# A change to a kernel

A Trainium2 kernel in raw Bass. Each change is traced through the code before it is run; then its result is given, and at the end why.

## The inputs

From the reference program:

~~~python
D_MODEL = 1024
BATCH = 1
SEQ = 512
DEPTH = 1
DEC_BATCH = 8
DEC_SEQ = 1
PAST_LEN = 2048
PAGE_SIZE = 128
DA_HEADS = D_MODEL // 256
DA_QK = 64
DA_V = 2 * DA_QK
DA_QCOLS = DA_HEADS * 2 * DA_QK
DA_COLS = 2 * DA_QCOLS + DA_HEADS * DA_V
DA_SCALE = DA_QK ** -0.5
RW_DIM = D_MODEL // 2
RW_HEAD = 64
RW_HEADS = RW_DIM // RW_HEAD
RW_W_LORA = 64
RW_A_LORA = 64
RW_G_LORA = 128
RW_PROJ = 3 * RW_DIM + RW_W_LORA + RW_A_LORA + RW_G_LORA
RW_GN_EPS = 64e-5
IN_COLS = DA_COLS + RW_PROJ
MIX_WIDTH = DA_HEADS * DA_V + RW_DIM
D_FF = ((8 * D_MODEL // 3 + 127) // 128) * 128
ROPE_THETA = 10000.0
QBLOCK = 128
ALPHA = (2 * DEPTH) ** 0.25
BETA = (8 * DEPTH) ** -0.25
LN_EPS = 1e-5
NEG = -1e30
kernel_name = 'hymba_diffattn_rwkv7_macaron_deepnorm_step'
~~~

The reference program's inputs, by name, type and shape:

~~~text
x_prompt: float32 [1, 512, 1024]
x_sample: float32 [8, 1, 1024]
cache_k: float32 [1, 160, 128, 4, 128]
cache_v: float32 [1, 160, 128, 4, 128]
state_wkv: float32 [1, 8, 8, 64, 64]
state_shift: float32 [1, 8, 1, 1792]
page_table: int32 [8, 16]
ffa_w_gu: float32 [1, 1024, 5632]
ffa_w_down: float32 [1, 2816, 1024]
ffb_w_gu: float32 [1, 1024, 5632]
ffb_w_down: float32 [1, 2816, 1024]
ln1_g: float32 [1, 1024]
ln1_b: float32 [1, 1024]
ln2_g: float32 [1, 1024]
ln2_b: float32 [1, 1024]
ln3_g: float32 [1, 1024]
ln3_b: float32 [1, 1024]
w_in: float32 [1, 1024, 3328]
w_out: float32 [1, 1024, 1024]
da_lq1: float32 [1, 64]
da_lk1: float32 [1, 64]
da_lq2: float32 [1, 64]
da_lk2: float32 [1, 64]
da_subln_g: float32 [1, 128]
rw_mu: float32 [1, 1792]
rw_w0: float32 [1, 512]
rw_w2: float32 [1, 64, 512]
rw_a0: float32 [1, 512]
rw_a2: float32 [1, 64, 512]
rw_g2: float32 [1, 128, 512]
rw_k_k: float32 [1, 512]
rw_k_a: float32 [1, 512]
rw_r_k: float32 [1, 8, 64]
rw_lnx_g: float32 [1, 512]
rw_lnx_b: float32 [1, 512]
~~~

## The kernel

This version passes the check below. Parts that the changes do not touch are left out, as marked.

~~~python
import math
import numpy as np
import concourse.bass as bass
from concourse import mybir
from contextlib import ExitStack
P = 128
D_MODEL, SEQ, DEC = 1024, 512, 8
TOK = SEQ + DEC
HALF = TOK // 2
DC = D_MODEL // P
D_FF = 2816
FC = D_FF // P
# ... lines 13 to 44 left out
class Product:
    def __init__(self, body, times, before=None):
        self.body, self.times = body, times
# ... lines 48 to 54 left out
        self.slabs = 2 * len(body)
# ... lines 56 to 61 left out
    def slab(self, i, k):
        return i * self.slabs + (2 * self.block0 + k)
    def slot(self, k):
        return (2 * self.block0 + k) % 4
    def set_uses(self, i, k):
        s = self.body[k // 2][2][k % 2]
        begun = sum(blk[3] for blk in self.body[:k // 2 + 1] if s in blk[2])
        return i * self.used[s] + (self.used0[s] + begun - 1)
PAIR_BODY = [(0, DC, (0, 1), True, True), (0, DC, (2, 3), True, True)]
IN_BODY = [(0, DC, (0, 1), True, True), (0, DC, (0, 1), True, True)]
DOWN_BODY = [(sum(DOWN_K[:r]), DOWN_K[r], sets, r == 0, r == 3) for sets in ((0, 1), (2, 3)) for r in range(4)]
def wait_from_one(eng, sem, value):
    if not isinstance(value, int) or value > 0:
        eng.wait_ge(sem, value)
def layer(nc, x_in, gu_a, down_a, w_in, w_out, gu_b, down_b, consts, vecs, lams, lora, g2,
# ... lines 77 to 85 left out
    outp = Product(PAIR_BODY[::-1], 2, inp_tail)
# ... lines 87 to 91 left out
    with ctx:
        def sb(name, shape, dt=f32, to=ctx):
            return to.enter_context(nc.sbuf_tensor(name, shape, dt))
        def sem(name):
            return ctx.enter_context(nc.semaphore(name))
        acc = [ctx.enter_context(nc.psum_tensor(f"acc{n}", [P, 2, 512], f32)) for n in range(4)]
        trunk = ExitStack()
        XH = sb("x_hi", [P, DC, TOK], f32r, trunk)
        XL = sb("x_lo", [P, DC, TOK], f32r, trunk)
        RAW = [sb(f"weights_raw{n}", [P, DC, 2 * P], f32, trunk) for n in range(2)]
        WH = [sb(f"weights_hi{n}", [P, DC, P], f32r, trunk) for n in range(4)]
        WL = [sb(f"weights_lo{n}", [P, DC, P], f32r, trunk) for n in range(4)]
# ... lines 104 to 122 left out
        Y = sb("y_sum", [P, DC, TOK])
        SCR = sb("scratch", [P, 6, TOK])
        VEC = sb("feature_vectors", [P, NVEC])
        MEAN = sb("mean_weights", [P, P])
# ... lines 127 to 129 left out
        HH = sb("hidden_hi", [P, FC, TOK], f32r, ffn)
        HL = sb("hidden_lo", [P, FC, TOK], f32r, ffn)
# ... lines 132 to 164 left out
        GS = (SCR[:, 2, :], SCR[:, 3, :])
        GROUP_STAT = SCR[:, 5, 0:HALF]
        ZERO = SCR[:, 4, 0:P]
        sems = {}
        def g(name):
            if name not in sems:
                sems[name] = sem(name)
            return sems[name]
        raw_ready = [sem(f"raw_ready{n}") for n in range(2)]
        split_hi, split_lo, slab_used = sem("split_hi"), sem("split_lo"), sem("slab_used")
        acc_free = [sem(f"acc_free{n}") for n in range(4)]
# ... lines 176 to 178 left out
        x_hi, x_ready = sem("x_hi_done"), sem("x_ready")
        gated, hidden, h_hi, h_ready = sem("gated"), sem("hidden"), sem("h_hi"), sem("h_ready")
        y_ready = sem("y_ready")
        squared, var_done, std_done, rstd_done, scaled = (
            sem(n) for n in ("squared", "var_done", "std_done", "rstd_done", "scaled"))
        stored = sem("stored")
        proj_ready = sem("proj_ready")
        def halves(t):
            return t.rearrange("p (a n) -> p a n", a=2)
        def accv(s):
            return acc[s][:, :, 0:HALF]
        def load_weights(sp, pr, i, src):
            for b, (k0, nk, _, _, _) in enumerate(pr.body):
                wait_from_one(sp, split_lo, 2 * (pr.block(i, b) - 1))
                slot = pr.raw_slot(b)
                sp.dma_start(RAW[slot][:, 0:nk, :], src(i, b)).then_inc(raw_ready[slot], 16)
        HALVES = [RAW[0][:, 4 * n:4 * n + 4, :].rearrange("p k (a n) -> p (k a) n", n=P) for n in range(2)]
        def first_low(dve, k):
            dve.wait_ge(split_hi, k + 1)
            nc.vector.tensor_tensor(WL[k][:, :, :], HALVES[k], WH[k][:, :, :].bitcast(f32), ALU.subtract).then_inc(split_lo, 1)
        def split_high(act, pr, i, k):
            b = k // 2
            nk, slot = pr.body[b][1], pr.raw_slot(b)
            act.wait_ge(raw_ready[slot], pr.raw_count(i, b))
            wait_from_one(act, slab_used, pr.slab(i, k) - 3)
            nc.scalar.activation(WH[pr.slot(k)][:, 0:nk, :], RAW[slot][:, 0:nk, P * (k % 2):P * (k % 2) + P],
                                 ACT.Copy).then_inc(split_hi, 1)
        def split_low(dve, pr, i, k):
            b = k // 2
            nk, slot = pr.body[b][1], pr.raw_slot(b)
# ... lines 209 to 215 stand in the diff
            if begins:
# ... lines 217 to 222 stand in the diff
                    for a in range(2):
                        mm = nc.tensor.matmul(acc[s][:, a, 0:HALF], w[slot][:, t, :],
                                              x[:, k0 + t, HALF * a:HALF * a + HALF],
# ... lines 226 to 233 stand in the diff
                s, slot = sets[b % 2], pr.slot(b)
                if k not in seen:
                    seen[k] = 0
                    pe.wait_ge(split_lo, pr.slab(i, b) + 1)
                    wait_from_one(pe, acc_free[s], pr.set_uses(i, b))
                if t not in order:
                    order.append(t)
                    pe.wait_ge(ready[0], ready[1] + len(order))
                seen[k] += 1
                for m, (w, x) in enumerate(((WH, hi), (WH, lo), (WL, hi))):
                    for a in range(2):
                        mm = nc.tensor.matmul(acc[s][:, a, 0:HALF], w[slot][:, t, :], x[:, t, HALF * a:HALF * a + HALF],
                                              start=seen[k] == 1 and m == 0, stop=seen[k] == nk and m == 2)
                if seen[k] == nk:
                    mm.then_inc(slab_used, 1)
        def woven(count, order, alone):
            shared = [(k, t) for t in order[:-alone] for k in range(count)]
            return shared + [(k, t) for k in range(count) for t in order[-alone:]]
        def multiply(pe, pr, i, hi, lo, ready=None, order=None):
            for k in range(pr.slabs):
                multiply_slab(pe, pr, i, k, hi, lo, ready, order)
        def gate_up_scalar(act, pr, u, i, ahead, ahead_i):
            for k in range(4):
                split_high(act, ahead, ahead_i, k)
                if k < 2:
                    act.wait_ge(slab_used, pr.slab(i - 1, k) + 1)
                    wait_from_one(act, hidden, 2 * (i - 2) + k + 1 + u * FC)
                    nc.scalar.activation(halves(SCR[:, k, :]), accv(k), ACT.Silu).then_inc(acc_free[k], 1)
                if k >= 2:
                    act.wait_ge(hidden, 2 * (i - 1) + k - 1 + u * FC)
                    nc.scalar.activation(HH[:, bass.ds(2 * (i - 1) + k - 2, 1), :], SCR[:, k:k + 1, :],
                                         ACT.Copy).then_inc(h_hi, 1)
        def gate_up_vector(dve, pr, u, i, ahead, ahead_i):
            for k in range(4):
                split_low(dve, ahead, ahead_i, k)
                if k >= 2:
                    c = 2 * (i - 1) + k - 2
                    dve.wait_ge(acc_free[k - 2], pr.set_uses(i - 1, k - 2) + 1)
                    dve.wait_ge(slab_used, pr.slab(i - 1, k) + 1)
                    dve.tensor_tensor(halves(SCR[:, k, :]), halves(SCR[:, k - 2, :]), accv(k),
                                      ALU.mult).then_inc(hidden, 1)
                    dve.wait_ge(h_hi, c + 1 + u * FC)
                    dve.tensor_tensor(HL[:, bass.ds(c, 1), :], SCR[:, k:k + 1, :],
                                      HH[:, bass.ds(c, 1), :].bitcast(f32), ALU.subtract).then_inc(acc_free[k], 1)
        def residual(dve, pr, i, k, c, coef):
            s = pr.body[k // 2][2][k % 2]
            dve.wait_ge(slab_used, pr.slab(i, k) + 1)
            chunk = halves(Y[:, bass.ds(c, 1), :].rearrange("p a n -> p (a n)"))
            xh = halves(XH[:, bass.ds(c, 1), :].rearrange("p a n -> p (a n)").bitcast(f32))
            xl = halves(XL[:, bass.ds(c, 1), :].rearrange("p a n -> p (a n)").bitcast(f32))
            nc.vector.scalar_tensor_tensor(out=chunk, in0=xh, scalar=coef, in1=accv(s), op0=ALU.mult,
                                           op1=ALU.add).then_inc(acc_free[s], 1)
            dve.wait_ge(acc_free[s], pr.set_uses(i, k) + 1)
            nc.vector.scalar_tensor_tensor(out=chunk, in0=xl, scalar=coef, in1=chunk, op0=ALU.mult,
                                           op1=ALU.add).then_inc(y_ready, 1)
        NORMED = (dn_a, outp, dn_b)
        def set_of(n, s):
            return (s + 2) % 4 if n == 1 else s
        QUART = TOK // 4
        def last_slab(n, c):
            return c - 4 if n == 1 else (6, 7, 14, 15)[c - 4]
# ... lines 295 to 300 stand in the diff
            else:
                eng.wait_ge(acc_free[last_set(n, c)], NORMED[n].set_uses(1, last_slab(n, c)) + 1)
        def folded(m):
            return SCR[:, 1, QUART * m:QUART * m + QUART]
        def folded_mean_tensor(out, x, start, stop):
            for q in range(4):
                mm = nc.tensor.matmul(out[32 * q:32 * q + 32, 0:QUART], MEAN[:, 0:32], x[:, QUART * q:QUART * q + QUART],
# ... lines 308 to 316 stand in the diff
            act.wait_ge(g("first_mean"), n + 1)
# ... lines 318 to 324 stand in the diff
            dve_then(dve, nc.vector.scalar_tensor_tensor(out=Y[:, c, :], in0=XH[:, c, :].bitcast(f32), scalar=coef, in1=SCR[:, 0, :],
                                                         op0=ALU.mult, op1=ALU.subtract))
            nc.vector.scalar_tensor_tensor(out=Y[:, c, :], in0=XL[:, c, :].bitcast(f32), scalar=coef, in1=Y[:, c, :],
                                           op0=ALU.mult, op1=ALU.add).then_inc(g("late_based"), 1)
        def late_centre_vector(dve, n, c):
            dve.wait_ge(slab_used, NORMED[n].slab(1, last_slab(n, c)) + 1)
            dve.wait_ge(g("late_based"), 4 * n + c - 3)
            s = last_set(n, c)
            nc.vector.tensor_tensor(halves(Y[:, c, :]), accv(s), halves(Y[:, c, :]), ALU.add).then_inc(acc_free[s], 1)
        def square_scalar(act, n, c):
            centred(act, n, c)
            if c >= 4:
                act.wait_ge(var_done, DC * n + c - 3)
            nc.scalar.activation(SCR[:, 1 + c % 4, :], Y[:, c, :], ACT.Square).then_inc(squared, 1)
        def variance_tensor(pe, n, c):
            if c == 0:
                centred(pe, n, 4)
            pe.wait_ge(squared, DC * n + c + 1)
            folded_mean_tensor(acc[set_of(n, 0)][:, 0, :], SCR[:, 1 + c % 4, :], c == 0, c == DC - 1).then_inc(var_done, 1)
        def down_tensor(pe, pr, n):
            for k in range(pr.slabs):
                if k == 6:
                    for s in (2, 3):
                        pe.wait_ge(acc_free[s], pr.used0[s])
                multiply_slab(pe, pr, 0, k, HH, HL)
# ... lines 350 to 356 stand in the diff
                    for c in range(2 * k - 20, 2 * k - 18):
# ... lines 358 to 364 stand in the diff
            for k in range(pr.slabs):
                split_high(act, pr, 1, k)
                if k == 6:
                    first_mean_scalar(act, n)
                if k in (9, 10, 11, 12):
                    square_scalar(act, n, k - 9)
                if k in (14, 15):
                    square_scalar(act, n, k - 10)
            if following:
                for k in range(3):
                    split_high(act, following, 0, k)
            square_scalar(act, n, 6)
        def down_vector(dve, pr, n, following=None):
            for k in range(4, pr.slabs):
                split_low(dve, pr, 0, k)
                if k in (10, 11):
                    residual(dve, pr, 0, k - 4, k - 10, 2 * ALPHA)
            for k in range(pr.slabs):
                split_low(dve, pr, 1, k)
                if k in (2, 3):
                    residual(dve, pr, 0, k + 12, k, 2 * ALPHA)
# ... lines 386 to 396 left out
            if following:
                for k in range(2):
                    split_low(dve, following, 0, k)
            late_centre_vector(dve, n, 6)
            if following:
                split_low(dve, following, 0, 2)
        def out_tensor(pe, pr, n, hi, lo):
# ... lines 404 to 417 stand in the diff
            first_mean_scalar(act, n)
            split_high(act, following, 0, 0)
            for c in range(4):
                square_scalar(act, n, c)
            for k in range(1, 3):
                split_high(act, following, 0, k)
            for c in range(4, 7):
# ... lines 425 to 436 stand in the diff
            for m in (2, 3):
                dve.wait_ge(g(f"lo_restored{m}"), 16)
            base_vector(dve, n, 4, coef)
            late_centre_vector(dve, n, 4)
            split_low(dve, following, 0, 1)
            base_vector(dve, n, 5, coef)
            late_centre_vector(dve, n, 5)
            base_vector(dve, n, 6, coef)
# ... lines 445 to 458 stand in the diff
                    pick = VEC[:, V_PICK + q:V_PICK + q + 1].broadcast_to([P, P])
# ... lines 460 to 482 stand in the diff
                pool.wait_ge(g("shift_out"), n + 1)
                for c in POOL_SHIFTS:
                    pool.tensor_tensor(Y[:, c, :], Y[:, c, :], SCR[:, 0, :], ALU.subtract).then_inc(g("shifted_pool"), 1)
        POOL_SHIFTS = (2, 4, 6)
# ... lines 487 to 492 stand in the diff
            act.wait_ge(g("shift_spread"), n + 1)
            nc.scalar.activation(halves(SCR[:, 0, :]), accv(set_of(n, 1)), ACT.Copy).then_inc(g("shift_out"), 1)
            for c in range(DC):
                act.wait_ge(scaled, DC * n + c + 1)
                bias = VEC[:, V_LN + (2 * n + 1) * DC + c:V_LN + (2 * n + 1) * DC + c + 1]
                nc.scalar.activation(XH[:, c, :] if following else Y[:, c, :], Y[:, c, :], ACT.Identity, bias=bias).then_inc(x_hi, 1)
# ... lines 499 to 505 stand in the diff
            nc.vector.tensor_tensor(Y[:, c, :], Y[:, c, :], SCR[:, 0, :], ALU.subtract).then_inc(g("shift_taken"), 1)
        def last_norm_vector(dve, n):
            late_centre_vector(dve, n, DC - 1)
            dve.wait_ge(g("shift_squared"), n + 1)
            dve.wait_ge(var_done, DC * n + DC)
            nc.vector.tensor_tensor(folded(1), acc[0][:, 0, 0:QUART], folded(0), ALU.subtract).then_inc(g("variance"), 1)
# ... lines 512 to 517 left out
            for c in range(DC):
# ... lines 519 to 525 left out
                nc.vector.scalar_tensor_tensor(out=halves(Y[:, c, :]), in0=halves(Y[:, c, :]), scalar=VEC[:, gain:gain + 1],
                                               in1=accv(2), op0=ALU.mult, op1=ALU.mult).then_inc(scaled, 1)
                if c in mine and mine.index(c) + 2 < len(mine):
                    shift_sub_last(dve, mine[mine.index(c) + 2])
        def shift_sub_last(dve, c):
            nc.vector.tensor_tensor(halves(Y[:, c, :]), halves(Y[:, c, :]), accv(1), ALU.subtract).then_inc(g("shift_taken"), 1)
        def norm_vector(dve, n, following=None):
            late_centre_vector(dve, n, DC - 1)
            dve.wait_ge(g("shift_squared"), n + 1)
            dve.wait_ge(var_done, DC * n + DC)
            nc.vector.tensor_tensor(folded(1), acc[set_of(n, 0)][:, 0, 0:QUART], folded(0), ALU.subtract).then_inc(g("variance"), 1)
            dve.wait_ge(std_done, n + 1)
            nc.vector.reciprocal(folded(3), folded(2)).then_inc(rstd_done, 1)
            shift_sub_vector(dve, n, 0)
            for c in range(DC):
                dve.wait_ge(g("inverse_spread") if c == 0 else g("inverse_out"), 2 * n + 1 if c == 0 else n + 1)
                dve.wait_ge(g("shift_taken"), DC * n + c + 1)
                gain = V_LN + 2 * n * DC + c
                nc.vector.scalar_tensor_tensor(out=halves(Y[:, c, :]), in0=halves(Y[:, c, :]), scalar=VEC[:, gain:gain + 1],
                                               in1=halves(SCR[:, 5, :]) if c else accv(set_of(n, 2)), op0=ALU.mult,
# ... lines 546 to 557 stand in the diff
            nc.vector.scalar_tensor_tensor(out=XL[:, c, :], in0=Y[:, c, :], scalar=VEC[:, b:b + 1],
                                           in1=XH[:, c, :].bitcast(f32), op0=ALU.add,
                                           op1=ALU.subtract).then_inc(x_ready, 1)
        def gate_up(step, eng, pr, u, following):
            step(eng, pr, u, 1, pr, 1)
            with eng.Fori(2, pr.times) as i:
                step(eng, pr, u, i, pr, i)
            step(eng, pr, u, pr.times, following, 0)
# ... lines 566 to 572 stand in the diff
                multiply(pe, pr, i, XH, XL)
        class Chain:
            def __init__(self, eng, sem):
                self.eng, self.sem, self.n = eng, sem, 0
            def __call__(self, ins):
                self.n += 1
                ins.then_inc(self.sem, 1)
                self.eng.wait_ge(self.sem, self.n)
        links = {}
        def chain(eng, name, ins):
            if name not in links:
                links[name] = Chain(eng, g(name))
            links[name](ins)
        def dve_then(dve, ins):
            chain(dve, "dve_links", ins)
# ... lines 588 to 597 left out
        def bank(n):
            return acc[n // 2][:, n % 2, :]
# ... lines 600 to 602 left out
        def projected(eng):
            for s in range(2):
                eng.wait_ge(acc_free[s], outp.used0[s])
# ... lines 606 to 610 left out
        def slab_of(j):
            if j < 4:
                return inp_head, 0, j
            return (inp, j // 4 - 1, j % 4) if j < 4 * inp.times + 4 else (inp_tail, 0, j % 4)
        def slab_set(j):
            pr, i, k = slab_of(j)
            return pr.body[k // 2][2][k % 2]
        def slab_drains(j):
            pr, i, k = slab_of(j)
            return pr.set_uses(i, k) + 1
        def projected_chunk(eng, c):
            j = CHUNK.index(c)
            eng.wait_ge(acc_free[slab_set(j)], slab_drains(j))
        def was_shifted(eng, c):
            eng.wait_ge(g("shifted"), SHIFTED.index(c) + 1)
# ... lines 626 to 629 left out
        def ring_order():
            jobs = []
            def add(name, reader, banks=1):
                jobs.append((name, reader, banks))
# ... lines 634 to 732 left out
        begun = {"pe": 0, "v": 0, "s": 0}
        def was_taken(eng, name):
            eng.wait_ge(g("bank_read_" + READER[name]), READS[name])
        def full(eng, name):
            eng.wait_ge(g("bank_full"), JOB_AT[name] + 1)
# ... lines 738 to 798 left out
        def decay_gate_scalar(act, i):
# ... lines 800 to 802 left out
            nc.scalar.activation(halves(LW), accv(2), ACT.Sigmoid, bias=pv(i, 0)).then_inc(g("decay_read"), 1)
        def rate_gate_scalar(act, i):
            act.wait_ge(g("lora_done"), 2 * i + 2)
            nc.scalar.activation(halves(AG), accv(2), ACT.Sigmoid, bias=pv(i, 1)).then_inc(g("rate_read"), 1)
        def gates_scalar(act, i, w, a):
            act.wait_ge(g("step_columns"), i)
            nc.scalar.activation(halves(LW), w, ACT.Sigmoid, bias=pv(i, 0)).then_inc(g("bank_read_s"), 1)
            nc.scalar.activation(halves(AG), a, ACT.Sigmoid, bias=pv(i, 1)).then_inc(g("bank_read_s"), 1)
# ... lines 811 to 857 left out
        def keys_inverse_vector(dve, i):
            was_taken(dve, ("keys", i))
            dve_then(dve, nc.vector.tensor_scalar(KN[:, 0:HALF], KN[:, 0:HALF], 1e-12, None, ALU.max))
            nc.vector.reciprocal(KN[:, 0:HALF], KN[:, 0:HALF]).then_inc(g("keys_inverse"), 1)
        def keys_taken_vector(dve, i):
            name = ("inv_keys", i)
            take(dve, name)
            was_read(nc.vector.scalar_tensor_tensor(out=halves(KN), in0=halves(pj(16 + i)), scalar=pv(i, 2), in1=wide(name),
# ... lines 866 to 876 left out
        def keys_vector(dve, i):
            dve.wait_ge(g("keys_normed"), i + 1)
            then = lambda ins: dve_then(dve, ins)
# ... lines 880 to 897 left out
        def swap_pair(n):
            return acc[3] if n in (0, 2, 4) else acc[2]
# ... lines 900 to 910 left out
        def rope_vector(dve, n):
# ... lines 912 to 915 left out
            nc.vector.tensor_tensor(halves(Y[:, 4, :]), swap_pair(n)[:, :, 0:HALF], halves(SIN), ALU.mult).then_inc(g("rope_sin"), 1)
# ... lines 917 to 919 left out
        def drain_scalar(act, j):
            pr, i, k = slab_of(j)
            s, c = slab_set(j), CHUNK[j]
            act.wait_ge(slab_used, pr.slab(i, k) + 1)
            if c < 12:
                nc.scalar.activation(halves(pj(c)), accv(s), ACT.Copy, scale=SCALE if c < DA_HEADS else 1.0)\
                    .then_inc(acc_free[s], 1)
            else:
                act.wait_ge(g("vectors_set"), 1)
                nc.scalar.activation(halves(pj(c)), accv(s), ACT.Copy, scale=KEPT[:, c - 12:c - 11])
                nc.scalar.activation(SHROWS[:, c - 12, :], acc[s][:, 1, HALF - DEC - 1:HALF], ACT.Copy).then_inc(g("dblock"), 1)
        def shift_vector(dve, j):
            s, c = slab_set(j), CHUNK[j]
            mu, out, raw = VEC[:, V_MU + c - 12:V_MU + c - 11], pj(c), acc[s]
            dve.wait_ge(g("dblock"), SHIFTED.index(c) + 1)
            for o, b, w in ((1, 0, HALF - 1), (HALF + 1, 1, SEQ - HALF - 1)):
                nc.vector.scalar_tensor_tensor(out=out[:, o:o + w], in0=raw[:, b, 0:w], scalar=mu, in1=out[:, o:o + w],
                                               op0=ALU.mult, op1=ALU.add)
            nc.vector.scalar_tensor_tensor(out=out[:, HALF:HALF + 1], in0=raw[:, 0, HALF - 1:HALF], scalar=mu,
                                           in1=out[:, HALF:HALF + 1], op0=ALU.mult, op1=ALU.add).then_inc(acc_free[s], 1)
            nc.vector.tensor_tensor(out[:, SEQ:TOK], out[:, SEQ:TOK], SHIFT[:, c - 12, :], ALU.add).then_inc(g("shifted"), 1)
        def vectors_vector(dve):
            then = lambda ins: dve_then(dve, ins)
# ... lines 943 to 953 left out
            dve.wait_ge(g("lam_exps"), 1)
            then(nc.vector.tensor_tensor(LAM[:, 0:1], LAM[:, 3:4], LAM[:, 2:3], ALU.subtract))
            then(nc.vector.tensor_scalar(LAM[:, 4:5], LAM[:, 0:1], -LAM_INIT, None, ALU.add))
        def input_tensor(pe):
            pe_groups = 0
            for j in range(N_IN):
# ... lines 960 to 966 stand in the diff
                    pe.wait_ge(acc_free[2], inp.used0[2])
                    pe.wait_ge(acc_free[3], inp.used0[3])
                    pe.wait_ge(g("consts_in"), 16)
                if 4 <= j < 12:
                    swap_tensor(pe, j - 4)
                if j in (12, 18):
# ... lines 973 to 982 left out
                if j in (15, 21):
                    pe.wait_ge(g("keys_squared"), j // 21 + 1)
                    pe.wait_ge(g("rate_read"), j // 21 + 1)
                    summed_tensor(acc[2], const(C_HEAD), KN).then_inc(g("keys_summed"), 1)
# ... lines 987 to 993 left out
        def input_scalar(act):
            for j in range(N_IN):
                if j + 4 < N_IN:
                    split_high(act, *slab_of(j + 4))
# ... lines 998 to 1012 left out
                if j in (15, 21):
                    act.wait_ge(g("keys_summed"), j // 21 + 1)
                    nc.scalar.activation(halves(KN), accv(2), ACT.Sqrt).then_inc(g("keys_normed"), 1)
# ... lines 1016 to 1021 left out
        def input_vector(dve):
            for j in range(N_IN):
                if j + 4 < N_IN:
                    split_low(dve, *slab_of(j + 4))
# ... lines 1026 to 1056 left out
        def page(k, n):
            slot = page_slot(k)
            if slot < RING_GROUPS:
                return PG[slot][:, n, :]
            return (PROJ[:, (0, 1, 4, 5)[n], 0:SEQ] if slot == RING_GROUPS else
# ... lines 1062 to 1118 left out
        def decode_sums_vector(dve):
            then = lambda ins: dve_then(dve, ins)
            dve.wait_ge(g("d_exp"), 2)
            dve.wait_ge(g("late_in"), 16)
            then(nc.vector.tensor_tensor(SM[:, 2:3], SM[:, 2:3], SM[:, 7:8], ALU.add))
            then(nc.vector.tensor_tensor(SM[:, 2:3], SM[:, 2:3], SM[:, 13:14], ALU.add))
            then(nc.vector.reciprocal(SM[:, 3:4], SM[:, 2:3]))
            then(nc.vector.tensor_scalar(SM[:, 4:5], late(L_SIGN + 1, 1), LAM[:, 4:5], late(L_SIGN, 1), ALU.mult, ALU.add))
            then(nc.vector.tensor_tensor(SM[:, 5:6], SM[:, 3:4], SM[:, 4:5], ALU.mult))
            then(nc.vector.tensor_scalar(CW[:, :], late(L_ROWS, 64), SM[:, 5:6], None, ALU.mult))
            nc.vector.tensor_scalar(WO[:, :], CW[:, :], SM[:, 7:8], None, ALU.mult).then_inc(g("d_columns"), 1)
# ... lines 1130 to 1135 left out
        def decode_weights_tensor(pe, r):
# ... lines 1137 to 1147 left out
            nc.tensor.matmul(bank(DECODE_BANK)[:, 0:64], MEAN[:, :], WO[:, :], start=True, stop=True).then_inc(g("own_spread"), 1)
# ... lines 1149 to 1177 left out
        def decode_own_vector(dve):
# ... lines 1179 to 1182 left out
            for s in range(2):
                ins = nc.vector.tensor_tensor(out[:, :, :, s], new[:, :, :, s], own[:, :, :, s, s], ALU.mult)
# ... lines 1185 to 1274 left out
        def attention_max_vector(dve, t, a, b):
            if logits_at(t, a, b):
                i, qt = logits_at(t, a, b)
                dve.wait_ge(g("logits"), 4 * i + qt + 1)
                nc.vector.reduce_max(small(qt, 0, 2), acc[2][:, :, 0:P * (qt + 1)], AX.X, negate=True).then_inc(g("max_neg"), 1)
# ... lines 1280 to 1563 left out
        def last_tensor(pe):
            begun = ([], {})
# ... lines 1566 to 1667 left out
        def states_out(eng, two):
            for i in two:
                eng.wait_ge(g("step_state"), i + 1)
                eng.dma_start(wkv_s_out[i, :, :], ST[i % 2][:, :]).then_inc(g("states_out"), 16)
                was_taken(eng, ("S", NCH - 1, i))
                eng.dma_start(wkv_out[i, :, :], state(i, NCH)).then_inc(g("states_out"), 16)
# ... lines 1674 to 1769 left out
        def step_out_vector(dve, i):
            name = ("step2", i)
            take(dve, name)
            ins = nc.vector.tensor_tensor(by_request(VB), by_request(one(name)), UNIT, ALU.mult)
# ... lines 1774 to 1778 left out
        def bonus_terms_vector(dve, i):
            dve.wait_ge(g("r_weighted"), i + 1)
            dve.wait_ge(g("step_read"), i + 1)
            nc.vector.scalar_tensor_tensor(out=pj(12 + i), in0=pj(12 + i), scalar=pv(i, 4), in1=pj(16 + i), op0=ALU.mult,
                                           op1=ALU.mult).then_inc(g("bonus_terms"), 1)
# ... lines 1784 to 1786 left out
        def bonus_vector(dve, i):
            name = ("bonus", i)
            take(dve, name)
            was_read(nc.vector.tensor_tensor(halves(pj(20 + i)), wide(name), halves(pj(20 + i)), ALU.mult), name)
# ... lines 1791 to 1793 left out
        def finish_vector(dve, i):
            u = i % 2
            take(dve, ("inv", i))
            was_read(nc.vector.scalar_tensor_tensor(out=halves(OT[u][:, :]), in0=halves(OT[u][:, :]), scalar=pv(i, 5),
# ... lines 1798 to 1802 left out
        def gate_vector(dve, i):
            u, name = i % 2, ("gate", i)
            dve.wait_ge(g("group_scaled"), i + 1)
            if i >= 2:
                was_taken(dve, name)
                nc.vector.tensor_tensor(Y[:, 4 + i, :], OT[u][:, :], SCR[:, i - 2, :], ALU.mult).then_inc(g("late_gated"), 1)
                return
            take(dve, name)
            was_read(nc.vector.tensor_tensor(halves(Y[:, 4 + i, :]), halves(OT[u][:, :]), wide(name), ALU.mult), name)
# ... lines 1812 to 1830 left out
        def levels_vector(dve, two, before, nxt):
            a, b = two
            for l in range(N_LEVELS):
# ... lines 1834 to 1841 left out
                for n, i in enumerate(two):
# ... lines 1843 to 1857 left out
                if l == 3:
                    step_out_vector(dve, a)
                    bonus_terms_vector(dve, a)
# ... lines 1861 to 1885 left out
        def chain_vector(dve, two, nxt):
            a, b = two
            for n in range(1, NCH):
# ... lines 1889 to 1892 left out
                        was_taken(dve, ("D", i))
                    if n == NCH - 1 and i >= 2:
                        dve.wait_ge(g("states_out"), 2 * 32)
                    was_read(nc.vector.scalar_tensor_tensor(out=state(i, n + 1), in0=one(name)[:, 0:CH], scalar=GAIN[:, i, n:n + 1],
                                                            in1=DG[i % 2][:, CH * n:CH * n + CH], op0=ALU.mult, op1=ALU.add), name)
                if nxt and n == 1:
# ... lines 1899 to 1910 stand in the diff
                            mixed_low(dve, i + 1, ML.chunks[4 + i], Y[:, 4 + i, :], MH.chunks[4 + i])
                    if n in (5, 6):
                        bonus_vector(dve, n - 3)
                    if n in (2, 3, 5, 6):
                        rms_inverse_vector(dve, (2, 3, 5, 6).index(n))
            if nxt:
# ... lines 1917 to 1937 left out
        def last_vector(dve):
            for c in range(1, DA_HEADS):
                rms_scale_vector(dve, c)
            for k in range(2):
                split_low(dve, outp, 0, k)
# ... lines 1943 to 1947 left out
            split_low(dve, outp, 0, 2)
            finish_vector(dve, 2)
            finish_vector(dve, 3)
            split_low(dve, outp, 0, 3)
# ... lines 1952 to 1955 left out
        RMS = SCR[:, 4, 0:SEQ]
        RMS_SQUARES = [SCR[:, n, 0:SEQ] for n in (2, 3, 4, 5)]
# ... lines 1958 to 1965 left out
        def rms_tensor(pe):
            for i in range(DA_HEADS):
                pe.wait_ge(g("m_squared"), i + 1)
                for q in range(4):
                    mm = nc.tensor.matmul(bank(RMS_BANK)[32 * q:32 * q + 32, P * i:P * i + P], MEAN[:, 0:32],
# ... lines 1971 to 1998 left out
        def request_squares_tensor(pe):
# ... lines 2000 to 2002 left out
            ring_full(nc.tensor.matmul(one(name)[:, 0:32], MEAN[:, :], SM8[:, :], start=True, stop=True))
        def request_scale_vector(dve):
            was_taken(dve, ("request_squares", 0))
            dve_then(dve, nc.vector.reciprocal(SM8[:, :], SM8[:, :]))
# ... lines 2007 to 2019 left out
        def mixed_low(dve, n, out, src, high, done=1):
            dve.wait_ge(g("mix_hi"), n)
            ins = nc.vector.tensor_tensor(out, src, high.bitcast(f32), ALU.subtract)
# ... lines 2023 to 2026 left out
        def _(sp):
# ... lines 2028 to 2055 left out
            def input_block(n):
                pr, i, k = slab_of(2 * n)
                wait_from_one(sp, split_lo, 2 * (pr.block(i, k // 2) - 1))
                slot = pr.raw_slot(k // 2)
                sp.dma_start(RAW[slot][:, :, :], w_in[ORDER[n][0] // 2, :, :].rearrange("p (k n) -> p k n", n=2 * P))\
                    .then_inc(raw_ready[slot], 16)
            first = gu_a[0, :, :].rearrange("p (s k n) -> p s k n", s=2, k=DC)
            sp.dma_start(HALVES[0], first[:, 0, :, :]).then_inc(g("first_raw"), 16)
            sp.wait_ge(x_loaded[2], 16)
            sp.dma_start(HALVES[1], first[:, 1, :, :]).then_inc(raw_ready[0], 16)
# ... lines 2066 to 2073 left out
            sp.wait_ge(slab_used, 2 * inp_head.block0)
# ... lines 2075 to 2081 left out
            sp.wait_ge(x_ready, 2 * DC)
# ... lines 2083 to 2085 left out
            sp.dma_start(hi_dram, XH[:, :, :].bitcast(f32)).then_inc(g("spilled"), 16)
            input_block(5)
            sp.dma_start(lo_dram, XL[:, :, :].bitcast(f32)).then_inc(g("spilled"), 16)
# ... lines 2089 to 2118 left out
            sp.dma_start(XH[:, :, :].bitcast(f32), hi_dram).then_inc(g("hi_restored"), 16)
            for b in range(2):
                wait_from_one(sp, split_lo, 2 * (outp.block(1, b) - 1))
                slot = outp.raw_slot(b)
                sp.dma_start(RAW[slot][:, :, :], by_pair(w_out)(1, b)).then_inc(raw_ready[slot], 16)
# ... lines 2124 to 2126 left out
                for m in (0, 1) if b == 0 else (2, 3):
                    sp.dma_start(XL[:, 2 * m:2 * m + 2, :].bitcast(f32), lo_dram[:, 2 * m:2 * m + 2, :]).then_inc(g(f"lo_restored{m}"), 16)
# ... lines 2129 to 2131 left out
            for c in range(DC):
                sp.wait_ge(x_hi, 3 * DC + c + 1)
# ... lines 2134 to 2136 left out
        def _(pool):
            pool.memset(MEAN[:, :], 1.0 / D_MODEL).then_inc(consts_set, 1)
# ... lines 2139 to 2147 left out
        def _(act):
            for n, (c0, c1) in enumerate(X_PARTS):
                act.dma_start(Y[:, c0:c1, :], x_in[:, c0:c1, :]).then_inc(x_loaded[n], 16)
            act.wait_ge(consts_set, 6)
            nc.scalar.activation(EPS[:, 5:6], EPS[:, 0:1], ACT.Copy)
            for c in range(DC):
# ... lines 2154 to 2156 left out
                nc.scalar.activation(XH[:, c, :], Y[:, c, :], ACT.Copy).then_inc(x_hi, 1)
                if c == 0:
                    act.wait_ge(g("first_raw"), 16)
                    nc.scalar.activation(WH[0][:, :, :], HALVES[0], ACT.Copy).then_inc(split_hi, 1)
            act.wait_ge(raw_ready[0], 16)
            nc.scalar.activation(WH[1][:, :, :], HALVES[1], ACT.Copy).then_inc(split_hi, 1)
# ... lines 2163 to 2178 left out
        def _(dve):
            for c in range(DC):
                dve.wait_ge(x_hi, c + 1)
                nc.vector.tensor_tensor(XL[:, c, :], Y[:, c, :], XH[:, c, :].bitcast(f32),
                                        ALU.subtract).then_inc(x_ready, 1)
# ... lines 2184 to 2294 left out
~~~

## The check

Each version is built for the chip and then run in the instruction-level simulator with its race detector on. The run must end, and the outputs must be finite and agree with the reference within bounds. A version can fail by a data race, a semaphore race, a deadlock, NaN or inf, wrong values, a read of memory that it has not written, or a refusal by the build. The simulator fills memory that was never written with NaN and refuses most reads of bytes that still belong to an earlier tile.

## Change 1, to the kernel above

~~~diff
--- before.py
+++ after.py
@@ -209,7 +209,7 @@
             dve.wait_ge(split_hi, pr.slab(i, k) + 1)
             nc.vector.tensor_tensor(WL[pr.slot(k)][:, 0:nk, :], RAW[slot][:, 0:nk, P * (k % 2):P * (k % 2) + P],
                                     WH[pr.slot(k)][:, 0:nk, :].bitcast(f32), ALU.subtract).then_inc(split_lo, 1)
-        def multiply_slab(pe, pr, i, k, hi, lo, ready=None, order=None):
+        def multiply_slab(pe, pr, i, k, hi, lo, ready=None, order=None, inside=None):
             k0, nk, sets, begins, ends = pr.body[k // 2]
             s, slot = sets[k % 2], pr.slot(k)
             pe.wait_ge(split_lo, pr.slab(i, k) + 1)
@@ -217,6 +217,8 @@
                 wait_from_one(pe, acc_free[s], pr.set_uses(i, k))
             tiles = order if order and k == 0 else list(range(nk))
             for t in tiles:
+                if inside and t == tiles[-1]:
+                    inside()
                 if ready and k == 0:
                     pe.wait_ge(ready[0], ready[1] + tiles.index(t) + 1)
                 for n, (w, x) in enumerate(((WH, hi), (WH, lo), (WL, hi))):
@@ -226,8 +228,27 @@
                                               start=begins and t == tiles[0] and n == 0,
                                               stop=ends and t == tiles[-1] and n == 2)
             mm.then_inc(slab_used, 1)
-        def multiply_woven(pe, slabs, seq, hi, lo, ready, begun=None):
+        def multiply_woven(pe, slabs, seq, hi, lo, ready, begun=None, hi_ready=None):
             order, seen = begun or ([], {})
+            if hi_ready:
+                t = seq[0][1]
+                first = [k for k, u in seq[:3]]
+                seq = seq[3:]
+                order.append(t)
+                pe.wait_ge(hi_ready[0], hi_ready[1] + 1)
+                for m, (w, x) in enumerate(((WH, hi), (WL, hi), (WH, lo))):
+                    if m == 2:
+                        pe.wait_ge(ready[0], ready[1] + 1)
+                    for k in first:
+                        pr, i, b = slabs[k]
+                        s, slot = pr.body[b // 2][2][b % 2], pr.slot(b)
+                        if m == 0:
+                            seen[k] = 1
+                            pe.wait_ge(split_lo, pr.slab(i, b) + 1)
+                            wait_from_one(pe, acc_free[s], pr.set_uses(i, b))
+                        for a in range(2):
+                            nc.tensor.matmul(acc[s][:, a, 0:HALF], w[slot][:, t, :], x[:, t, HALF * a:HALF * a + HALF],
+                                             start=m == 0, stop=False)
             for n, (k, t) in enumerate(seq):
                 pr, i, b = slabs[k]
                 _, nk, sets, _, _ = pr.body[b // 2]
@@ -295,6 +316,11 @@
         def last_set(n, c):
             k = last_slab(n, c)
             return NORMED[n].body[k // 2][2][k % 2]
+        def was_summed(eng, n, c):
+            if n == 1:
+                eng.wait_ge(acc_free[outp.body[c // 2][2][c % 2]], outp.set_uses(0, c) + 1)
+            else:
+                eng.wait_ge(y_ready, 2 * n + c + 1)
         def centred(eng, n, c):
             if c < 4:
                 eng.wait_ge(g("early_centred"), 4 * n + c + 1)
@@ -308,9 +334,12 @@
                                       start=start, stop=stop)
             return mm
         def first_mean_tensor(pe, n):
-            pe.wait_ge(g("first_summed"), 2 * (n + 1))
-            for a in range(2):
-                mm = nc.tensor.matmul(acc[set_of(n, 2)][:, a, 0:HALF], MEAN[:, :], SCR[:, 5, HALF * a:HALF * a + HALF], start=True, stop=True)
+            for c in range(3):
+                was_summed(pe, n, c)
+            for c in range(3):
+                for a in range(2):
+                    mm = nc.tensor.matmul(acc[set_of(n, 2)][:, a, 0:HALF], MEAN[:, :], Y[:, c, HALF * a:HALF * a + HALF],
+                                          start=c == 0, stop=c == 2)
             mm.then_inc(g("first_mean"), 1)
         def first_mean_scalar(act, n):
             nc.scalar.activation(EPS[:, 5:6], EPS[:, n:n + 1], ACT.Sqrt)
@@ -318,7 +347,7 @@
             nc.scalar.activation(halves(SCR[:, 0, :]), accv(set_of(n, 2)), ACT.Copy, scale=DC / 3.0).then_inc(g("first_mean_out"), 1)
         def early_centre_vector(dve, n, c):
             dve.wait_ge(g("first_mean_out"), n + 1)
-            dve.wait_ge(y_ready, 4 * n + c + 1)
+            was_summed(dve, n, c)
             nc.vector.tensor_tensor(Y[:, c, :], Y[:, c, :], SCR[:, 0, :], ALU.subtract).then_inc(g("early_centred"), 1)
         def base_vector(dve, n, c, coef):
             dve.wait_ge(g("first_mean_out"), n + 1)
@@ -350,7 +379,7 @@
             for k in range(pr.slabs):
                 if k == 8:
                     pe.wait_ge(g("first_mean_out"), n + 1)
-                multiply_slab(pe, pr, 1, k, HH, HL)
+                multiply_slab(pe, pr, 1, k, HH, HL, inside=(lambda: norm_ahead_tensor(pe, n, 6)) if k == 15 else None)
                 if k == 2:
                     first_mean_tensor(pe, n)
                 if k in (10, 11):
@@ -358,7 +387,6 @@
                         variance_tensor(pe, n, c)
                 if k in (12, 13):
                     variance_tensor(pe, n, k - 8)
-            variance_tensor(pe, n, 6)
         def down_scalar(act, pr, n, following=None):
             for k in range(4, pr.slabs):
                 split_high(act, pr, 0, k)
@@ -404,14 +432,12 @@
             for k in range(pr.slabs):
                 if k == 2:
                     pe.wait_ge(g("first_mean_out"), n + 1)
-                multiply_slab(pe, pr, 1, k, hi, lo)
+                multiply_slab(pe, pr, 1, k, hi, lo, inside=(lambda: norm_ahead_tensor(pe, n, 4)) if k == 3 else None)
                 if k == 0:
                     first_mean_tensor(pe, n)
                 if k == 2:
                     for c in range(4):
                         variance_tensor(pe, n, c)
-            for c in range(4, 7):
-                variance_tensor(pe, n, c)
         def out_scalar(act, pr, n, following):
             for k in range(pr.slabs):
                 split_high(act, pr, 1, k)
@@ -425,12 +451,19 @@
                 square_scalar(act, n, c)
         def out_vector(dve, pr, n, coef, following):
             for k in range(pr.slabs):
-                split_low(dve, pr, 1, k)
                 if k == 0:
                     dve.wait_ge(g("hi_restored"), 16)
                 if k % 2 == 0:
                     dve.wait_ge(g(f"lo_restored{k // 2}"), 16)
-                residual(dve, pr, 0, k, k, coef)
+                dve_then(dve, nc.vector.tensor_scalar(Y[:, k, :], XH[:, k, :].bitcast(f32), coef, None, ALU.mult))
+                nc.vector.scalar_tensor_tensor(out=Y[:, k, :], in0=XL[:, k, :].bitcast(f32), scalar=coef, in1=Y[:, k, :],
+                                               op0=ALU.mult, op1=ALU.add).then_inc(g("restored"), 1)
+            for k in range(pr.slabs):
+                s = pr.body[k // 2][2][k % 2]
+                split_low(dve, pr, 1, k)
+                dve.wait_ge(slab_used, pr.slab(0, k) + 1)
+                dve.wait_ge(g("restored"), k + 1)
+                nc.vector.tensor_tensor(halves(Y[:, k, :]), accv(s), halves(Y[:, k, :]), ALU.add).then_inc(acc_free[s], 1)
             for c in range(4):
                 early_centre_vector(dve, n, c)
             split_low(dve, following, 0, 0)
@@ -445,14 +478,18 @@
             base_vector(dve, n, 7, coef)
             late_centre_vector(dve, n, 6)
             split_low(dve, following, 0, 2)
+        def norm_ahead_tensor(pe, n, c0):
+            pe.wait_ge(g("all_summed"), 5 * (n + 1))
+            for c in range(c0, DC - 1):
+                variance_tensor(pe, n, c)
+            for m, x in enumerate((SCR[:, 5, :], Y[:, DC - 2, :])):
+                folded_mean_tensor(acc[set_of(n, 0)][:, 1, :], x, m == 0, False)
+                shift_spread_tensor(n, x, m == 0, False)
         def norm_tensor(pe, n):
-            pe.wait_ge(g("all_summed"), 6 * (n + 1))
-            folded_mean_tensor(acc[set_of(n, 0)][:, 1, :], SCR[:, 5, :], True, False)
-            shift_spread_tensor(n, SCR[:, 5, :], True)
             centred(pe, n, DC - 1)
             folded_mean_tensor(acc[set_of(n, 0)][:, 1, :], Y[:, DC - 1, :], False, True).then_inc(g("shift_folded"), 1)
             variance_tensor(pe, n, DC - 1)
-            shift_spread_tensor(n, Y[:, DC - 1, :], False).then_inc(g("shift_spread"), 1)
+            shift_spread_tensor(n, Y[:, DC - 1, :], False, True).then_inc(g("shift_spread"), 1)
             pe.wait_ge(rstd_done, n + 1)
             for s in (set_of(n, 2), set_of(n, 0)):
                 for q in range(4):
@@ -460,23 +497,17 @@
                     mm = nc.tensor.matmul(acc[s][:, q // 2, QUART * (q % 2):QUART * (q % 2) + QUART], pick, folded(3),
                                           start=True, stop=True)
                 mm.then_inc(g("inverse_spread"), 1)
-        def shift_spread_tensor(n, x, first):
+        def shift_spread_tensor(n, x, start, stop):
             for a in range(2):
-                mm = nc.tensor.matmul(acc[set_of(n, 1)][:, a, 0:HALF], MEAN[:, :], x[:, HALF * a:HALF * a + HALF], start=first, stop=not first)
+                mm = nc.tensor.matmul(acc[set_of(n, 1)][:, a, 0:HALF], MEAN[:, :], x[:, HALF * a:HALF * a + HALF], start=start, stop=stop)
             return mm
         def norm_pool(pool, n):
-            for c in range(1, 3):
-                pool.wait_ge(y_ready, 4 * n + c + 1)
+            for c in range(1, DC - 2):
+                centred(pool, n, c)
                 if c > 1:
-                    pool.wait_ge(g("first_summed"), 2 * n + c - 1)
+                    pool.wait_ge(g("all_summed"), 5 * n + c - 1)
                 elif n:
                     pool.wait_ge(g("shift_spread"), n)
-                pool.tensor_tensor(SCR[:, 5, :], Y[:, 0, :] if c == 1 else SCR[:, 5, :], Y[:, c, :], ALU.add)\
-                    .then_inc(g("first_summed"), 1)
-            for c in range(1, DC - 1):
-                centred(pool, n, c)
-                if c > 1:
-                    pool.wait_ge(g("all_summed"), 6 * n + c - 1)
                 pool.tensor_tensor(SCR[:, 5, :], Y[:, 0, :] if c == 1 else SCR[:, 5, :], Y[:, c, :], ALU.add)\
                     .then_inc(g("all_summed"), 1)
             if n == 2:
@@ -487,6 +518,7 @@
         def norm_scalar(act, n, following=None):
             square_scalar(act, n, DC - 1)
             act.wait_ge(g("shift_folded"), n + 1)
+            act.wait_ge(var_done, DC * n + DC)
             nc.scalar.activation(folded(0), acc[set_of(n, 0)][:, 1, 0:QUART], ACT.Square).then_inc(g("shift_squared"), 1)
             act.wait_ge(g("variance"), n + 1)
             nc.scalar.activation(folded(2), folded(1), ACT.Sqrt, bias=EPS[:, n:n + 1]).then_inc(std_done, 1)
@@ -499,7 +531,7 @@
                 if following and c == 0:
                     act.wait_ge(g("inverse_spread"), 2 * (n + 1))
                     nc.scalar.activation(halves(SCR[:, 5, :]), accv(set_of(n, 0)), ACT.Copy).then_inc(g("inverse_out"), 1)
-                if following and c == 2:
+                if following and c == 1:
                     split_high(act, following, 0, 3)
         def shift_sub_vector(dve, n, c):
             dve.wait_ge(g("shift_out"), n + 1)
@@ -546,12 +578,9 @@
                                                op1=ALU.mult).then_inc(scaled, 1)
                 if c + 1 < DC:
                     shift_sub_vector(dve, n, c + 1)
-                if following and c >= 1:
-                    low_part(dve, n, c - 1)
-                if following and c == 2:
+                low_part(dve, n, c)
+                if c == 1:
                     split_low(dve, following, 0, 3)
-            if following:
-                low_part(dve, n, DC - 1)
         def low_part(dve, n, c):
             b = V_LN + (2 * n + 1) * DC + c
             dve.wait_ge(x_hi, DC * (n + 1) + c + 1)
@@ -566,7 +595,8 @@
         def gate_up_tensor(pe, pr, n):
             if n:
                 seq = [(k, t) for t in (0, 1) for k in range(3)] + [(3, 0), (3, 1)] + woven(4, list(range(2, DC)), 2)
-                multiply_woven(pe, [(pr, 0, k) for k in range(4)], seq, XH, XL, (x_ready, DC * n))
+                pe.wait_ge(g("inverse_out"), 2)
+                multiply_woven(pe, [(pr, 0, k) for k in range(4)], seq, XH, XL, (x_ready, DC * n), hi_ready=(x_hi, DC * n))
             else:
                 multiply(pe, pr, 0, XH, XL, (x_ready, DC * n))
             with pe.Fori(1, pr.times) as i:
@@ -960,7 +990,8 @@
                 pr, i, k = slab_of(j)
                 if j == 0:
                     seq = [(n, t) for t in (0, 1) for n in range(3)] + [(3, 0), (3, 1)] + woven(4, list(range(2, DC)), 2)
-                    multiply_woven(pe, [slab_of(n) for n in range(4)], seq, XH, XL, (x_ready, DC))
+                    pe.wait_ge(g("inverse_out"), 1)
+                    multiply_woven(pe, [slab_of(n) for n in range(4)], seq, XH, XL, (x_ready, DC), hi_ready=(x_hi, DC))
                 if j > 3:
                     multiply_slab(pe, pr, i, k, XH, XL)
                 if j == 4:
@@ -1899,12 +1930,13 @@
                     decode_max_vector(dve, 3)
                 if n == 4:
                     step_out_vector(dve, b)
-                    if nxt:
-                        decode_sums_vector(dve)
-                    bonus_terms_vector(dve, b)
+                if nxt and n == 5:
+                    decode_sums_vector(dve)
                 if nxt and n >= 5:
                     for name in OPENED_AT[n]:
                         opened_vector(dve, name)
+                if n == 5:
+                    bonus_terms_vector(dve, b)
                 if not nxt:
                     if n == 1:
                         for i in range(2):
~~~

### Trace

1. Hunks in order.
- `multiply_slab` gains `inside`, called before the last tile.
- `multiply_woven` gains a `hi_ready` head: three slabs on the first tile, hi products before lo.
- `was_summed` is added: `y_ready` for n=0,2, `acc_free` for n=1.
- `first_mean_tensor` sums Y[0..2] on PE instead of reading SCR[5].
- `early_centre_vector` uses `was_summed`.
- `down_tensor` and `out_tensor` move the late variances into `norm_ahead_tensor`, inside the last slab.
- `out_vector` forms coef·x in Y first (`restored`), then adds PSUM.
- `norm_tensor` and `shift_spread_tensor` are split; `norm_pool` makes five sums.
- `norm_scalar` gains a `var_done` wait; split_high 3 moves to c==1.
- `norm_vector` runs `low_part(c)` at once; split_low 3 moves to c==1.
- `gate_up_tensor` and `input_tensor` wait on `inverse_out` and pass `hi_ready`.
- `chain_vector` moves `decode_sums_vector` and `bonus_terms_vector` from n==4 to n==5.

2. `y_ready` counts. `residual` adds 4 for n=0; `out_vector` no longer increments; n=2 adds 4. `was_summed` waits `2 * n + c + 1`: 1..4 for n=0 and 5..8 for n=2. They agree.
For n=1 the outp body is reversed, sets (2,3) then (0,1), so c=0..3 wait on acc_free[2], [3], [0], [1] at `set_uses(0, c) + 1`. The final `tensor_tensor` on Y[c] makes that increment. It matches.

3. Is the first-mean bank free?
- n=0 and n=2: the target is acc[2], last written by slab 14 of pass 0. Residual c=2 drains it, and `was_summed(…,2)` needs that residual's second instruction. Slab 8, the next user, waits `first_mean_out`.
- n=1: the target is `set_of(1,2)` = 0, pass 0's slab 2, drained by exactly the c=2 wait. Slab 2 of pass 1 waits `first_mean_out`.
- The groups run c=0 start, c=2 stop, with the two `a` halves in separate banks, so no start clears the other. `early_centre_vector` overwrites Y only after `first_mean_out`, hence after PE's reads.

4. `out_vector` now writes Y[0..3] before `slab_used`. Could Y[0..3] still hold product operands? The former code wrote Y[0] in `residual(0,0)` before pass 1 slab 0 could begin, since that slab waits acc_free[2]. Pass 1 still reads every mixed chunk, so Y[0..3] does not hold them. The `mixed_low` sources are ordered by `mix_hi` and by DVE's waits. The chain is closed: `dve_then` covers the first write, and `restored` k+1 is awaited before the PSUM add.

5. Could DVE now wait for `lo_restored1` with nobody to supply it? SP issues m=0 and m=1 in the same `b == 0` step, whose printed wait is `split_lo >= 2*(block(1,0)-1)`, met by pass 0 splits in `last_vector`. Lines 2124 to 2126 are left out. Nothing printed makes the restore depend on pass 1's split.

6. `norm_ahead_tensor` in the down product, called in slab 15, which writes acc[3]. It waits `all_summed` 5(n+1); the pool loop c=1..5 gives five. `variance_tensor(6)` waits squared 8n+7, which needs `centred` 6, from `late_centre_vector(6)`, which waits slab 14. Slab 14's increment was issued before slab 15.
ACT reaches `square_scalar(6)` after split_high of following 0..2. The last waits `slab-3`, i.e. slab 14 counted, not slab 15. DVE does split_low following 0,1 and then late centre 6. No cycle closes on slab 15; lines 386 to 396 are left out.

7. Same for outp, inside slab 3: variances 4,5,6. c=4,5,6 centre from slabs 0,1,2; ACT's split_high(following,0,2) needs N-1 slabs, met after slab 2. Slab 3 writes acc[1], while norm-ahead writes acc[2] and acc[3], drained by late centres 4 and 5, whose squares PE has awaited.
In the down case acc[0] and acc[1] drain through centres 4 and 5 likewise. The variance sits in bank 0 and the folded mean in bank 1. The Trainium skill's PSUM page says a first matmul clears only its bank and the quadrants it writes, so the groups do not disturb each other.

8. Sum terms: SCR[5] carries Y0..Y5 (`range(1, DC - 2)`), then Y6 in norm-ahead, then Y7 in `norm_tensor` with stop. Eight chunks, start only at m==0. Pool overwrites SCR[5] for later n after `shift_spread` n, and after `centred`, which DVE performs after reading the inverse from SCR[5]. Both readers are ordered.
The ACT write of folded(0) into SCR[1] has the new `var_done` wait, so PE's reads of that buffer are complete.

9. `hi_ready` head for the input, n=1 in units of DC: PE waits `inverse_out` 1, then `x_hi` 9. Can it overwrite a set still being read? ACT reads set 1 (`shift_out`) before XH[0]; DVE reads set 2 in the c=0 scaling, before `scaled`, hence before x_hi 9. ACT reads set 0 in the `inverse_out` instruction itself, which is awaited. DVE's variance read of acc[0] comes before rstd.
For gate b: `inverse_out` 2 covers set 2; set 0 is covered by scaled; set 3 by `shift_out`; set 1 by late centre 7 through `set_uses`. Clear.

10. Head arithmetic. `seq[:3]` is (0,0),(1,0),(2,0); order=[0], seen=1. Products run WH·hi (start), WL·hi, then WH·lo after x_ready +1. The remaining sequence begins with t=1, waits x_ready +2, and seen becomes 2, so there is no second start. (3,0) finds seen absent, waits its split and starts its own set. Each slab still reaches 8 and increments `slab_used` once, in the old order.

11. `norm_vector` c=0: scaled, shift of chunk 1, `low_part(0)` waits x_hi, which ACT supplies after scaled 0; ACT then does `inverse_out`, which DVE awaits at c=1. At c==1 ACT writes XH[1], then split_high 3; DVE does `low_part(1)`, then split_low 3. No crossed wait. PE may hold at slab 3 until this, and nothing in `norm_vector` needs PE then.

12. `chain_vector`: does PE need `d_columns` or `bonus_terms` before the n=5 banks that DVE takes? Ring order and the PE chain are in left-out lines. Printed consumers: `bonus_vector(2)` at n=5 and (3) at n=6, both after `bonus_terms_vector(b)` in DVE order. `decode_sums_vector` still precedes the opened jobs. No cycle can be shown; this remains the least visible point.

13. Weighing: the riskiest printed access is the early overwrite of accumulator sets by the woven head, closed by `pe.wait_ge(g("inverse_out"), …)` with x_hi after `scaled`. The residual risk is a hang from the moved chain work against hidden PE order. The forecast is that the run ends with agreeing values.

Verdict before the run: it passes the check (chance of passing: 77 in 100).

### Result

The version passed the check. It also gave the right result on a Trainium2 chip.

## Why change 1 passed

A near version failed with a data race:

~~~text
PsumBankConflict: PSUM bank conflict (core 0): PE WRITE(acc2) and the earlier DVE READ(acc2) both use PSUM bank 4, partitions 0-31, and nothing orders them: the earlier instruction is DVE instruction #120 and engine PE is only synchronized with DVE instructions through #119.
[cut]
~~~

From that version to this one:

~~~diff
--- before.py
+++ after.py
@@ -337,4 +337,5 @@
             for c in range(3):
                 was_summed(pe, n, c)
+            for c in range(3):
                 for a in range(2):
                     mm = nc.tensor.matmul(acc[set_of(n, 2)][:, a, 0:HALF], MEAN[:, :], Y[:, c, HALF * a:HALF * a + HALF],
~~~

The weak point is the new `first_mean_tensor`. Its three-chunk sum on PE writes `acc[set_of(n, 2)]`, the very set whose drain yields chunk 2. For n=0 and n=2 that is `acc[2]`, filled by slab 14 of pass 0 and read by `residual(dve, pr, 0, k + 12, k, 2 * ALPHA)` at k=2.

The passing version runs all three `was_summed` waits in their own loop before the first matmul. The c=2 wait, on `y_ready`, therefore orders that drain ahead of the write with `start=c == 0`. For n=1 the set is `acc[0]`, and the c=2 wait is on its `acc_free`.

The near version lacks the second `for c in range(3):`, so chunk 0's matmul follows only chunk 0's wait. The message reports PE writing `acc2`, bank 4, after an unordered DVE read #120, with PE synchronized only through #119. Likely #119 is `split_low` for slab 2, which PE had awaited, and #120 the first instruction of the residual behind it.

The rule is in the message and in the Trainium skill's PSUM page: two engines may not touch one bank and quadrant unordered. The page reports wrong data and an error on chip for such an overlap; the near version on chip is not run. This version was right on chip.

The trace in hindsight. The forecast was right. Step 3 decided it: it named the set, slab 14 and the residual for c=2 that drains it, though it did not say that the c=2 wait must precede the c=0 matmul. Steps 4 and 9 to 11 recount correctly against the printed lines. Steps 5, 6 and 12 partly rested on left-out lines; the run settles their doubts about a hang in the simulator, and the chip gave the right result.

To carry over. When a matmul group takes over a PSUM set that an input chunk is still being drained from, check that the wait for that drain precedes the group's first write, not just the matmul that reads the chunk.
